# A change to a kernel

A Trainium2 kernel in Tile. Each change is traced through the code before it is run; then its result is given, and at the end why.

## The inputs

From the reference program:

~~~python
D_MODEL = 1024
BATCH = 1
SEQ = 256
DEPTH = 2
PLE_DIM = 256
D_FF = 2752
M_HEADS = 4
M_HEAD_DIM = 256
M_WIDTH = M_HEADS * M_HEAD_DIM
M_CHUNK = 64
CONV_K = 4
A_Q_HEADS = 16
A_KV_HEADS = 4
A_HEAD_DIM = 64
A_GROUP = A_Q_HEADS // A_KV_HEADS
A_WIDTH = A_Q_HEADS * A_HEAD_DIM
A_KV_WIDTH = A_KV_HEADS * A_HEAD_DIM
WINDOW = 128
A_BLOCK = 128
EPS = 1e-6
N_IN = 4 * M_WIDTH + 2 * M_HEADS + A_WIDTH + 2 * A_KV_WIDTH + 2 * D_MODEL
kernel_name = "hybrid_mlstm_swa_macaron_ple"
_drawn_inputs = setup_inputs
def setup_inputs(seed: int = 0) -> dict:
    key = jax.random.key(seed)
    ks = jax.random.split(key, 32)
    def w(k, fan_in, fan_out, scale=1.0):
        return jax.random.normal(k, (DEPTH, fan_in, fan_out), jnp.float32) * (scale * fan_in ** -0.5)
    def gain(k, n):
        return 1.0 + 0.05 * jax.random.normal(k, (DEPTH, n), jnp.float32)
    f_bias = jnp.linspace(3.0, 6.0, M_HEADS, dtype=jnp.float32)[None, :] + 0.1 * jax.random.normal(ks[10], (DEPTH, M_HEADS), jnp.float32)
    return {
        "x": jax.random.normal(ks[0], (BATCH, SEQ, D_MODEL), jnp.float32),
        "p": jax.random.normal(ks[1], (DEPTH, BATCH, SEQ, PLE_DIM), jnp.float32),
        "ffn1_norm": gain(ks[2], D_MODEL),
        "ffn1_w_gate": w(ks[3], D_MODEL, D_FF),
        "ffn1_w_up": w(ks[4], D_MODEL, D_FF),
        "ffn1_w_down": w(ks[5], D_FF, D_MODEL, 0.5),
        "mix_norm": gain(ks[6], D_MODEL),
        "w_in": w(ks[7], D_MODEL, N_IN),
        "m_conv_w": jax.random.normal(ks[8], (DEPTH, CONV_K, 2 * M_WIDTH), jnp.float32) * (CONV_K ** -0.5),
        "m_conv_b": 0.02 * jax.random.normal(ks[9], (DEPTH, 2 * M_WIDTH), jnp.float32),
        "m_igate_b": 0.1 * jax.random.normal(ks[11], (DEPTH, M_HEADS), jnp.float32),
        "m_fgate_b": f_bias,
        "m_out_norm": gain(ks[12], M_WIDTH),
        "a_q_norm": gain(ks[13], A_HEAD_DIM),
        "a_k_norm": gain(ks[14], A_HEAD_DIM),
        "a_sinks": 0.5 * jax.random.normal(ks[15], (DEPTH, A_Q_HEADS), jnp.float32),
        "w_branch_m": w(ks[16], M_WIDTH, D_MODEL),
        "w_branch_a": w(ks[17], A_WIDTH, D_MODEL),
        "w_out": w(ks[18], D_MODEL, D_MODEL, 0.5),
        "ffn2_norm": gain(ks[19], D_MODEL),
        "ffn2_w_gate": w(ks[20], D_MODEL, D_FF),
        "ffn2_w_up": w(ks[21], D_MODEL, D_FF),
        "ffn2_w_down": w(ks[22], D_FF, D_MODEL, 0.5),
        "ple_norm": gain(ks[23], D_MODEL),
        "ple_gate_w": w(ks[24], D_MODEL, D_MODEL),
        "ple_proj_w": w(ks[25], PLE_DIM, D_MODEL, 0.5),
    }
def setup_inputs(seed=0):
    import zlib
    import numpy as np
    out = dict(_drawn_inputs(seed))
    spreads = {}
    factors = {'ffn1_norm': 3.786,
     'mix_norm': 3.174,
     'm_conv_b': 46.192,
     'm_igate_b': 200.0,
     'm_out_norm': 5.676,
     'a_q_norm': 8.0,
     'a_k_norm': 8.0,
     'a_sinks': 56.852,
     'ffn2_norm': 4.157,
     'ple_norm': 37.663}
    for name, (base, spread) in spreads.items():
        noise = np.random.default_rng([zlib.crc32(name.encode()), seed]).standard_normal(out[name].shape)
        drawn = base * np.exp(spread * noise) if base else spread * noise
        out[name] = __import__('jax').numpy.asarray(drawn.astype(out[name].dtype))
    for name, factor in factors.items():
        out[name] = (out[name] * factor).astype(out[name].dtype)
    return out
~~~

## The kernel

This version passes the check below. Parts that the changes do not touch are left out, as marked.

~~~python
# ... lines 1 to 5 stand in the diff
from concourse.engine_type import EngineType
from concourse.masks import make_identity
from concourse._compat import with_exitstack
F32 = mybir.dt.float32
F32R = mybir.dt.float32r
BF16 = mybir.dt.bfloat16
AF = mybir.ActivationFunctionType
# ... lines 13 to 15 left out
P = 128
D = 1024
T = 256
NT = T // P
KT = D // P
DEPTH = 2
F = 2752
NB = 512
# ... lines 24 to 26 left out
AQ, AKV, AG, AD = 16, 4, 4, 64
EPS = 1e-6
NEG = -1e30
# ... lines 30 to 45 stand in the diff
        self.wp = pool("w", RING)
        self.slots = pool("slots", 22)
        self.gp = pool("g", 1)
        self.sc = pool("sc", 5)
        self.small = pool("small", 6)
# ... lines 51 to 73 stand in the diff
        self.advance(chain)
# ... lines 75 to 86 stand in the diff
        return self.sc.tile([P, NB], dtype, tag="sc", name=self.name(base))
    def col(self, base, n=1):
        return self.small.tile([P, n], F32, tag=f"c{n}", name=self.name(base))
    def bank(self, base):
        return self.psum.tile([P, NB], F32, tag="ps", name=self.name(base))
# ... lines 92 to 98 stand in the diff
        nc.vector.memset(self.mhalf, -0.5)
        self.h = [c.tile([P, D], F32, name=f"h{t}") for t in range(NT)]
        self.ones = c.tile([MH, P], F32, name="ones")
        nc.vector.memset(self.ones, 1.0)
        def mask(out, base, step, channel):
            nc.gpsimd.memset(out, 0.0)
            nc.gpsimd.affine_select(out=out, in_=out, compare_op=ALU.is_ge, fill=NEG, base=base,
# ... lines 106 to 111 left out
    def load(self, parts, *copies):
        self.pending.append((parts, copies))
        return parts
    def columns(self, src, p=None):
        _, k, n = src.shape
        run = QU // n
        view = lambda raw: raw[:, : k * n].rearrange("p (k n) -> p k n", k=k)
        return self.load([Part(i * n, min(run, k - i), n) for i in range(0, k, run)], (view, src))
    def unit(self, w, c0, n=NB):
        src = w[:, c0 : c0 + n].rearrange("(k p) n -> p k n", p=P)
        k = min(KT, HU // n)
        return sum((self.columns(src[:, i : i + k, :]) for i in range(0, KT, k)), [])
# ... lines 124 to 157 stand in the diff
        mm(ps, xh, wl, start=False, stop=False, **kw)
        mm(ps, xl, wh, start=False, stop=stop, **kw)
    def project(self, units, xT, base, use, apart=0):
        units = [[(sum(q.k for q in unit[:i]), part) for i, part in enumerate(unit)] for unit in units]
        todo = [(n, k0, part) for n, unit in enumerate(units) for k0, part in unit]
        cut = apart if apart > 0 else len(todo) + apart if apart < 0 else 0
        first, second = todo[:cut], todo[cut:]
        both = lambda items: [(x, t) for x in items for t in range(NT)]
        single = lambda items: [(x, t) for t in range(NT) for x in items]
        order = single(first) + both(second) if apart >= 0 else both(first) + single(second)
# ... lines 168 to 197 stand in the diff
                    mm(o, part.hi[:, k, cc], xT[0](kk), start=kk == 0 and c % 2 == 0, stop=False, **kw)
                    mm(o, part.hi[:, k, cc], xT[1](kk), start=False, stop=False, **kw)
                    mm(o, part.lo[:, k, cc], xT[0](kk), start=False, stop=kk == KT - 1, **kw)
                kk += 1
            self.drop(part)
        return ps
    def split(self, hi, lo, src):
        self.nc.scalar.copy(hi, src)
        self.nc.vector.tensor_tensor(lo, src, hi.bitcast(F32), op=ALU.subtract)
    def transposes(self, src, n):
        ps = self.bank("tp")
        for j in range(n):
            self.nc.tensor.transpose(ps[:, j * P : (j + 1) * P], src[:, j * P : (j + 1) * P], self.ident)
        return ps[:, : n * P].rearrange("p (j t) -> p j t", j=n)
    def to_T(self, src, xT, k0, t, n=4):
        ps = self.transposes(src, n)
# ... lines 214 to 224 stand in the diff
        return g
    def sumsq(self, t, n, ss):
        junk = self.scr("sq")
        self.nc.scalar.activation(junk, self.h[t][:, n * NB : (n + 1) * NB], AF.Square, scale=1.0 / 32.0,
# ... lines 229 to 246 stand in the diff
        nc, ssq, g = self.nc, {}, []
        def prepare():
            if following is not None:
                g.append(self.gain(following[0]))
                following[2]()
        def then(n, t, y):
            hv = self.h[t][:, n * NB : (n + 1) * NB]
            nc.vector.scalar_tensor_tensor(hv, y, scale, hv, op0=ALU.mult, op1=ALU.add)
            if following is None:
                nc.sync.dma_start(self.out[0, t * P : (t + 1) * P, n * NB : (n + 1) * NB], hv)
                return
            if n == 0:
# ... lines 259 to 265 stand in the diff
        prepare, then = sink
        nk = (F + P - 1) // P
        rest = F - (nk - 1) * P
        low = slice(0, rest)
        hT = self.new_T("hid", nk)
        units = [self.unit(wg, 0), self.unit(wu, 0)]
        def by_token():
            sg = {}
            def use(n, t, ps):
                if n == 0:
                    sg[t] = self.scr("sg")
# ... lines 277 to 289 stand in the diff
        def silu(ps, p=slice(0, P)):
            out = [self.scr("sg")[p, : x.shape[-1]] for x in ps]
            for o, x in zip(out, ps):
                nc.scalar.activation(o, x[p], AF.Silu)
            return out
        def by_feature(c0, n):
# ... lines 296 to 302 stand in the diff
                return lambda raw: raw[:, : KT * P].rearrange("p (k n) -> p k n", k=KT)[:, :, i * rest : (i + 1) * rest]
            unit = self.load([Part(0, KT, P)], *[(half(i), w[:, c0:].rearrange("(k p) n -> p k n", p=P))
# ... lines 305 to 311 stand in the diff
        last_features(F - rest)
        down = []
        for k0 in range(0, nk - 2, 2):
            down += self.columns(wd[k0 * P : (k0 + 2) * P, :].rearrange("(k p) n -> p k n", p=P))
        down += self.load([Part(0, 1, D), Part(D, 1, D, low)], (lambda raw: raw[:, :D], wd[(nk - 2) * P : (nk - 1) * P, :]),
                          (lambda raw: raw[low, D:], wd[(nk - 1) * P :, :]))
        def down_run():
            prepare()
# ... lines 320 to 346 stand in the diff
        prepare, then = sink
        pT = self.new_T("pT", 2)
        pp = []
        wp = self.columns(a["ple_proj_w"][l].rearrange("(k p) n -> p k n", p=P))
        wg = self.pair(a["ple_gate_w"][l], 0)
        def run():
            prepare()
            for t in range(NT):
                self.to_T(self.p[l][:, t, :], pT, 0, t, 2)
            ps = {(t, n): self.bank("pp") for t in range(NT) for n in range(2)}
            for k in range(2):
                for t in range(NT):
                    self.tick()
                    self.need(wp[k])
                    tok = slice(t * P, (t + 1) * P)
# ... lines 362 to 370 left out
            def use(n, t, ps):
                sg = self.scr("sg")
                nc.scalar.activation(sg, ps, AF.Sigmoid)
                nc.vector.tensor_tensor(sg, sg, pp[t][:, n * NB : (n + 1) * NB], op=ALU.mult)
                then(n, t, sg)
            self.project(wg, xT, "pg", use, apart=8)
        self.jobs.append(run)
    def mix(self, l, xT, sink):
        nc, a = self.nc, self.a
        w_in = a["w_in"][l]
        prepare, then = sink
        half = lambda n: slice(n * NB, (n + 1) * NB)
        att, rec = Swa(self, l), Mlstm(self, l, xT)
        ga, og, gm = [], rec.og, []
        groups = []
        def job(units, xT, base, use, before=None, **kw):
            def run():
                if before is not None:
                    before()
                self.project(units, xT, base, use, **kw)
            self.jobs.append(run)
        self.preludes[l] = lambda: (self.per_feature(l), rec.prepare(w_in), att.prepare())
        def before_q():
# ... lines 394 to 403 stand in the diff
        job(self.pair(w_in, C_V), xT, "v", rec.values)
        def gate(c0, out, gain=None, done=None):
            g = []
            def before():
                out.extend(self.slot("gate") for _ in range(NT))
                if gain is not None:
                    g.append(self.gain(gain))
            def use(n, t, ps):
                o = out[t][:, half(n)]
                nc.scalar.activation(o, ps, AF.Tanh, scale=0.5)
                if g:
                    nc.vector.scalar_tensor_tensor(o, o, 1.0, g[0][:, half(n)], op0=ALU.add, op1=ALU.mult)
                    done.add((t, n))
# ... lines 417 to 431 left out
        for hp in range(MH // 2):
            for part in range(2):
                rec.qk_job(w_in, part, hp)
# ... lines 435 to 438 left out
        mT = self.new_T("mT")
        def use_m(n, t, ps):
# ... lines 441 to 447 stand in the diff
        nc, a = self.nc, self.a
        nc_t = 2 * D // P
        rows = self.small.tile([P, P], F32, tag="rows", bufs=1, name=self.name("rows"))
# ... lines 451 to 453 left out
        for i, key in enumerate(("a_q_norm", "a_k_norm")):
# ... lines 455 to 460 left out
        ps = self.bank("tp")
# ... lines 462 to 466 left out
    def run(self, stages=None):
# ... lines 468 to 479 left out
        first = xT = self.new_T("uT")
# ... lines 481 to 483 left out
        for i, (_, block, scale, _) in enumerate(plan):
            following = None
            if i + 1 < len(plan):
                following = (plan[i + 1][0], self.new_T("uT"), lambda l=plan[i + 1][3]: self.preludes.get(l, int)())
            block(xT, self.sink(scale, following))
            xT = following and following[1]
        with self.tc.manual_schedule(engines={EngineType.PE, EngineType.Activation, EngineType.DVE}):
            self.prefetch()
            self.preludes.get(plan[0][3], int)()
            for l in range(DEPTH):
                self.p[l] = self.const.tile([P, NT, 2 * P], F32, name=f"p{l}")
                nc.sync.dma_start(self.p[l], a["p"][l, 0].rearrange("(t p) n -> p t n", p=P))
            ss = [self.col("ss", 2) for _ in range(NT)]
            for t in range(NT):
# ... lines 498 to 504 stand in the diff
                self.tick()
class Mlstm:
    def __init__(self, tr, l, xT):
# ... lines 508 to 514 stand in the diff
        nc.sync.dma_start(raw, w_in[:, C_IF : C_IF + 2 * MH].rearrange("(k p) n -> p k n", p=P))
        self.raw = raw
        self.bias = []
        for key in ("m_igate_b", "m_fgate_b"):
            b = tr.small.tile([MH, 1], F32, tag=key, bufs=2, name=tr.name(key))
            nc.sync.dma_start(b, tr.a[key][self.l][:, None])
            self.bias.append(b)
    def gate_weights(self):
        tr, nc = self.tr, self.nc
# ... lines 524 to 530 left out
        tr, nc = self.tr, self.nc
        w = self.wif
        ps = tr.bank("if")[:, :T]
# ... lines 534 to 538 left out
    def scans(self, ps):
        tr, nc = self.tr, self.nc
        G = [tr.scr("gates")[:MH].rearrange("h (r t) -> h r t", r=2) for _ in range(3)]
        I, LF, Fs, A, M, m = (G[r // 2][:, r % 2, :] for r in range(6))
        e, a0x = A, I[:, :P]
        nM = tr.small.tile([MH, T + P], F32, tag="nM", bufs=1, name=tr.name("nM"))
        nc.vector.tensor_scalar(I, ps[:MH], self.bias[0], None, op0=ALU.add)
        nc.scalar.copy(LF, ps[32 : 32 + MH])
        nc.vector.tensor_scalar(LF, LF, self.bias[1], None, op0=ALU.add)
# ... lines 548 to 554 stand in the diff
            nc.vector.tensor_tensor_scan(Fs[:, b], tr.ones, LF[:, b], 0.0, op0=ALU.mult, op1=ALU.add)
        nc.vector.tensor_tensor(A, I, Fs, op=ALU.subtract)
# ... lines 557 to 560 left out
        nc.vector.tensor_scalar(a0x, A[:, blk[0]], Fs[:, P - 1 : P], None, op0=ALU.add)
        nc.vector.tensor_scalar(nM[:, :T], M, -1.0, None, op0=ALU.mult)
# ... lines 563 to 569 stand in the diff
        self.cols = tr.small.tile([P, 5, MH], F32, tag="gcols", bufs=1, name=tr.name("gcols"))
        nc.vector.tensor_copy(self.cols, pc.rearrange("p (i h) -> p i h", i=5))
        self.em = tr.small.tile([P, NT, MH], F32, tag="em", bufs=1, name=tr.name("em"))
        nc.scalar.activation(self.em, self.cols[:, 3:5, :], AF.Exp, scale=-1.0)
    def values(self, n, t, ps):
        tr = self.tr
        if n == 0:
            for part in range(2):
                v = tr.slot("v", F32R).rearrange("p (h n) -> p h n", h=MH)
                self.nc.gpsimd.memset(v[:, :, MD : MD + 1].bitcast(F32), 1.0 - part)
                self.nc.gpsimd.memset(v[:, :, MD + 1 :].bitcast(F32), 0.0)
                self.v[t, part] = v
        s = (slice(None), slice(2 * n, 2 * n + 2), slice(0, MD))
        tr.split(self.v[t, 0][s], self.v[t, 1][s], ps.rearrange("p (h n) -> p h n", h=2))
    def qk_job(self, w_in, part, hp):
        c0 = part * D + hp * NB
        unit = self.tr.unit(w_in, c0)
        def run():
            for i, ps in enumerate(self.tr.project_T(unit, self.xT, "z")):
                self.tr.start(self.conv(ps, part, 2 * hp + i, c0 // P + 2 * i))
        self.tr.jobs.append(run)
    def conv(self, ps, part, hd, f):
        tr, nc = self.tr, self.nc
        ps = ps.rearrange("p (c t) -> p c t", c=2)
        acc = tr.scr("cv").rearrange("p (c t) -> p c t", c=2)
# ... lines 595 to 607 stand in the diff
        if part == 0:
            self.q[hd] = hl
        else:
            self.chains.append(tr.later(self.head(hd, self.q[hd], hl)))
    def decays(self):
        tr, nc = self.tr, self.nc
        N = T + P
        for hd in range(MH):
            ps = tr.bank("wt")[:, :N]
            nc.tensor.matmul(ps, tr.ident[:MH, hd : hd + 1].to_broadcast([MH, P]), self.nM, start=True, stop=False,
                             skip_group_check=True)
            for o in (slice(0, P), slice(T, N)):
                nc.tensor.matmul(ps[:, o], tr.identb, tr.mask_st, start=False, stop=True, skip_group_check=True)
            if hd % 2 == 0:
                two = tr.slot("w")[:, : 2 * N].rearrange("p (h t) -> p h t", h=2)
            w = two[:, hd % 2, :]
            for i in range(3):
# ... lines 625 to 634 stand in the diff
        first = True
        for s, tt, o in spans:
            ss = slice(s * P, (s + 1) * P)
            for c in range(2):
                for x, y in ((0, 0), (0, 1), (1, 0)):
                    nc.tensor.matmul(sp[:, o], k[x][:, c, ss], q[y][:, c, tt], start=first, stop=c == 1 and x == 1,
                                     skip_group_check=True)
                    first = False
        w = tr.scr("ws")[:, :N]
# ... lines 644 to 652 stand in the diff
            pairs = [(0, slice(0, P))] if t == 0 else [(0, slice(P, T)), (1, slice(T, N))]
            for i, (s, o) in enumerate(pairs):
                tr.mm3(num[t], pt[:, 0, o], pt[:, 1, o], v[s, 0][:, hd, :], v[s, 1][:, hd, :], i == 0,
                       i == len(pairs) - 1)
        den = {}
        for t in range(NT):
            den[t], r[t], ss[t] = tr.col("den"), tr.col("rd"), tr.col("sm")
            pd = num[t][:, MD : MD + 1]
            nc.vector.tensor_tensor(den[t], pd, self.em[:, t, hd : hd + 1], op=ALU.max)
            nc.vector.scalar_tensor_tensor(den[t], pd, -1.0, den[t], op0=ALU.mult, op1=ALU.max)
# ... lines 663 to 679 stand in the diff
    def __init__(self, tr, l):
# ... lines 681 to 687 stand in the diff
        nc.sync.dma_start(self.sink, a["a_sinks"][l][None, :].to_broadcast([P, AQ]))
    def begin(self):
        tr, nc = self.tr, self.nc
        for s in range(NT):
            v = tr.slot("vpad", F32R)[:, : 2 * NB].rearrange("p (x h d) -> p x h d", x=2, h=AKV)
            nc.gpsimd.memset(v.bitcast(F32), 0.0)
            for part in range(2):
                self.vpad[s, part] = v[:, part]
        self.kT = tr.slot("kT", F32R)[:, : 4 * T].rearrange("p (x b t) -> p x b t", x=2, b=2)
        self.nsink = tr.small.tile([P, AQ], F32, tag="nsink", bufs=2, name=tr.name("nsink"))
        nc.vector.tensor_scalar(self.nsink, self.sink, -1.0, None, op0=ALU.mult)
    def rms(self, ps, n):
        tr, nc = self.tr, self.nc
        sq, ss, r = tr.scr("sq")[:, : n * AD], tr.col("s8", 8)[:, :n], tr.col("r8", 8)[:, :n]
        nc.scalar.activation(sq, ps, AF.Square, scale=1.0 / 8.0)
        nc.vector.tensor_reduce(ss, sq.rearrange("p (h d) -> p h d", d=AD), axis=AX.X, op=ALU.add)
        nc.vector.tensor_scalar(ss, ss, EPS, None, op0=ALU.add)
        tr.power(r, ss)
        return r
    def put(self, hi, lo, src, gain):
        self.nc.scalar.mul(hi, src, gain)
        self.nc.vector.scalar_tensor_tensor(lo, src, gain, hi.bitcast(F32), op0=ALU.mult, op1=ALU.subtract)
    def keys(self, t, ps):
# ... lines 711 to 717 stand in the diff
        for g in range(2):
            v = ps[:, n:].rearrange("p (b g d) -> p b g d", g=2, d=AD)[:, :, g, :]
            o = [self.vpad[t, part].rearrange("p (b g) d -> p b g d", g=2)[:, :, g, g * AD : (g + 1) * AD]
# ... lines 721 to 732 stand in the diff
                qn.rearrange("p (j g d) -> p g j d", g=2, d=AD)[:, g],
# ... lines 734 to 750 stand in the diff
        rows = slice(g * AD, (g + 1) * AD)
        tok = slice(t * P, (t + 1) * P)
        hd = slice(4 * (2 * p + g), 4 * (2 * p + g) + 4)
        pr = tr.slot("pr")[:, : 4 * S].rearrange("p (j s) -> p j s", j=4)
        mx, den, es = tr.col("mx", 4), tr.col("dn", 4), tr.col("es", 4)
        def scores(j0):
            ps = tr.bank("sc").rearrange("p (j s) -> p j s", j=per)
            mask = tr.band[:, 2 * P - S :]
            nc.tensor.matmul(ps, tr.identb, mask[:, None, :].to_broadcast([P, per, S]), start=True, stop=False,
                             skip_group_check=True)
            for j in range(per):
                for x, y in ((0, 0), (0, 1), (1, 0)):
                    nc.tensor.matmul(ps[:, j, :], self.qT[x](4 * p + j0 + j, tok, p=rows), self.kT[rows, y, p, :S],
                                     start=False, stop=x == 1, skip_group_check=True)
            return ps
        def weights(j0, ps):
            js = slice(j0, j0 + per)
            nc.vector.tensor_reduce(mx[:, js], ps, axis=AX.X, op=ALU.max)
            nc.vector.scalar_tensor_tensor(mx[:, js], mx[:, js], -0.125, self.nsink[:, hd][:, js], op0=ALU.mult,
                                           op1=ALU.min)
            for j in range(per):
# ... lines 772 to 818 stand in the diff
_INS = ["x", "p", "ffn1_norm", "ffn1_w_gate", "ffn1_w_up", "ffn1_w_down", "mix_norm", "w_in", "m_conv_w", "m_conv_b",
        "m_igate_b", "m_fgate_b", "m_out_norm", "a_q_norm", "a_k_norm", "a_sinks", "w_branch_m", "w_branch_a",
        "w_out", "ffn2_norm", "ffn2_w_gate", "ffn2_w_up", "ffn2_w_down", "ple_norm", "ple_gate_w", "ple_proj_w"]
def kernel(**inputs):
    import numpy as np
    import concourse.bacc as bacc
    from concourse.bass_utils import run_bass_kernel_spmd
    nc = bacc.Bacc("TRN2", target_bir_lowering=False, num_devices=1)
    arrays, args = {}, {}
    for name in _INS:
        arr = np.ascontiguousarray(inputs[name])
        arrays[f"in_{name}_dram"] = arr
        args[name] = nc.dram_tensor(f"in_{name}_dram", arr.shape, mybir.dt.from_np(arr.dtype), kind="ExternalInput").ap()
# ... lines 832 to 836 left out
~~~

## The check

Each version is built for the chip and then run in the instruction-level simulator with its race detector on. The run must end, and the outputs must be finite and agree with the reference within bounds. A version can fail by a data race, a semaphore race, a deadlock, NaN or inf, wrong values, a read of memory that it has not written, or a refusal by the build. The simulator fills memory that was never written with NaN and refuses most reads of bytes that still belong to an earlier tile. Tile gives a tile its slot at its first write; tiles of one tag take their slots in the order in which the code first writes them, while other ready work may be reordered; a deadlock over slots is found when the kernel is built. The race detector takes semaphore waits and drains, with what follows from them, as order. Queue order serves between TensorE's matmuls and transposes, except in the row-tile case below; on another engine it does not order a compute instruction's write after an earlier compute instruction's read, whatever the distance. It also counts as data races, when nothing orders them, two engines on one PSUM bank and 32-partition quadrant, reads included; two matmuls from different row tiles of one tiling mode into one bank and quadrant; and two Pool instructions in which different Q7 cores both read or both write the same 16 partitions, the cores being counted from each operand's start partition. A wait on an engine's compute instruction covers its earlier compute instructions. Most reads of SBUF or PSUM bytes last written under another tensor's name are refused, padding included.

## Change 1, to the kernel above

~~~diff
--- before.py
+++ after.py
@@ -1,5 +1,6 @@
 from collections import deque
 from contextlib import ExitStack
+from math import prod
 import concourse.bass as bass
 import concourse.tile as tile
 from concourse import mybir
@@ -30,16 +31,85 @@
 RAW = 2
 RING = 8
 LATE = 4
+ACTIVE = 3
+AHEAD = 0.7
 VW = MD + 2
 SLOT = MH * VW
 C_V, C_O, C_IF, C_AQ, C_AKV, C_GM, C_GA = 2048, 3072, 4096, 4104, 5128, 5640, 6664
 class Part:
     def __init__(self, c0, k, n, p=slice(0, P)):
         self.c0, self.k, self.n, self.p = c0, k, n, p
-        self.hi = self.lo = None
+        self.hi = self.lo = self.ready = None
+class Clock:
+    COST = {"tensor": (0.0, 1 / 2400), "scalar": (0.06, 1 / 1120), "vector": (0.06, 1 / 960), "gpsimd": (1.0, 1 / 960)}
+    SYNC = 0.15
+    DMA = (2.0, 2.9)
+    def __init__(self):
+        self.t = dict.fromkeys(self.COST, 0.0)
+        self.stage, self.dma = None, 0.0
+    @property
+    def now(self):
+        return self.t["tensor"]
+    def begin(self, **ready):
+        outer = self.stage
+        self.stage = {**(outer or {}), **ready}
+        return outer
+    def end(self, outer):
+        done = self.done()
+        self.stage = outer
+        return done
+    def done(self):
+        return max((self.stage or {}).values(), default=self.now)
+    def charge(self, engine, n):
+        stage = self.stage or {}
+        others = [d for e, d in stage.items() if e != engine and (engine not in stage or e == "scalar")]
+        fixed, per = self.COST[engine]
+        start = max([self.t[engine], self.now] + others)
+        self.t[engine] = start + fixed + n * per
+        if self.stage is not None:
+            self.stage[engine] = self.t[engine] + self.SYNC
+    def wait(self, ready):
+        self.t["tensor"] = max(self.now, ready)
+    def load(self, ready):
+        latency, width = self.DMA
+        self.dma = max(self.dma, ready, self.now) + width
+        return self.dma + latency
+class Timed:
+    def __init__(self, clock, name, engine):
+        self.clock, self.name, self.engine = clock, name, engine
+    def __getattr__(self, op):
+        issue = getattr(self.engine, op)
+        def call(*args, **kw):
+            aps = [x for x in (*args, *kw.values()) if hasattr(x, "shape")]
+            size = lambda x: prod(x.shape[1:])
+            self.clock.charge(self.name, size(aps[0]) if self.name == "tensor" else max(map(size, aps)))
+            return issue(*args, **kw)
+        return call
+class Core:
+    def __init__(self, clock, nc):
+        for name in clock.COST:
+            setattr(self, name, Timed(clock, name, getattr(nc, name)))
+        self.sync = nc.sync
+class XT:
+    def __init__(self, tr, base, nk):
+        def part():
+            tiles = [tr.slot(base, F32R)[:, : 4 * T].rearrange("p (k t) -> p k t", k=4) for _ in range(0, nk, 4)]
+            return lambda k, tok=slice(0, T), n=None, p=slice(0, P): (
+                tiles[k // 4][p, k % 4, tok] if n is None else tiles[k // 4][p, k % 4 : k % 4 + n, tok])
+        self.tr, self.hi, self.lo, self.writers = tr, part(), part(), []
+    def __getitem__(self, i):
+        return (self.hi, self.lo)[i]
+    def written(self, chain, k0, n, *ts):
+        self.writers.append((chain, range(k0, k0 + n), ts))
+    def wait(self, k, *ts):
+        for chain, ks, at in self.writers:
+            if k in ks and set(at) & set(ts):
+                self.tr.finish(chain)
 class Trunk:
     def __init__(self, ctx, tc, a, out):
-        self.tc, self.nc, self.a, self.out = tc, tc.nc, a, out
+        self.tc, self.a, self.out = tc, a, out
+        self.clock = Clock()
+        self.nc = Core(self.clock, tc.nc)
         pool = lambda name, bufs, **k: ctx.enter_context(tc.tile_pool(name=name, bufs=bufs, **k))
         self.const = pool("const", 1)
         self.rawp = pool("raw", RAW)
@@ -51,23 +121,26 @@
         self.psum = pool("psum", 8, space=PSUM)
         self.n = 0
         self.jobs, self.bg = [], []
-        self.pending, self.loaded, self.live = deque(), deque(), 0
+        self.pending, self.loaded = deque(), deque()
+        self.free, self.raws = deque([0.0] * RING), deque([0.0] * RAW)
         self.consts()
     def name(self, base):
         self.n += 1
         return f"{base}{self.n}"
     def tick(self):
         for chain in list(self.bg):
-            self.advance(chain)
+            if chain[1] <= self.clock.now:
+                self.advance(chain)
         self.feed()
     def advance(self, chain):
-        chain[1] -= 1
-        if chain[1] <= 0:
-            chain[1] = next(chain[0], 0)
-            if not chain[1]:
-                self.bg.remove(chain)
+        if chain not in self.bg:
+            return
+        outer = self.clock.begin()
+        if next(chain[0], self) is self:
+            self.bg.remove(chain)
+        chain[1] = self.clock.end(outer)
     def later(self, chain):
-        self.bg.append([chain, 1])
+        self.bg.append([chain, self.clock.done()])
         return self.bg[-1]
     def start(self, chain):
         chain = self.later(chain)
@@ -75,12 +148,14 @@
         return chain
     def finish(self, chain):
         while chain in self.bg:
+            self.clock.wait(chain[1])
             self.advance(chain)
-    def defer(self, ticks, fn, *args):
+    def defer(self, fn, *args):
         def chain():
-            yield ticks
             fn(*args)
-        self.start(chain())
+            return
+            yield
+        return self.later(chain())
     def slot(self, base, dtype=F32):
         return self.slots.tile([P, SLOT], dtype, tag="S", name=self.name(base))
     def scr(self, base, dtype=F32):
@@ -92,7 +167,7 @@
     def consts(self):
         nc, c = self.nc, self.const
         self.ident = c.tile([P, P], F32, name="ident")
-        make_identity(nc, self.ident)
+        make_identity(self.tc.nc, self.ident)
         self.identb = c.tile([P, P], BF16, name="identb")
         nc.vector.tensor_copy(self.identb, self.ident)
         self.mhalf = c.tile([P, 32], F32, name="mhalf")
@@ -124,34 +199,39 @@
     def pair(self, w, c0):
         return [self.unit(w, c0), self.unit(w, c0 + NB)]
     def prefetch(self):
-        nc = self.nc
         while self.pending and len(self.loaded) < RAW:
             parts, copies = self.pending.popleft()
             raw = self.rawp.tile([P, HU], F32, tag="raw", name=self.name("raw"))
             for view, src in copies:
-                nc.sync.dma_start(view(raw), src)
-            self.loaded.append((raw, deque(parts)))
-    def feed(self):
+                self.nc.sync.dma_start(view(raw), src)
+            self.loaded.append((raw, deque(parts), self.clock.load(self.raws.popleft())))
+    def feed(self, must=False):
         self.prefetch()
-        if not self.loaded or self.live == RING:
+        clock = self.clock
+        if not self.loaded or not self.free:
             return
-        raw, parts = self.loaded[0]
+        raw, parts, arrival = self.loaded[0]
+        if not must and max(self.free[0], arrival, clock.t["scalar"] - AHEAD, clock.t["vector"] - AHEAD) > clock.now:
+            return
+        outer = clock.begin(dma=max(self.free.popleft(), arrival))
         part = parts.popleft()
-        if not parts:
-            self.loaded.popleft()
         p, w = part.p, part.k * part.n
         hi = self.wp.tile([P, QU], F32R, tag="wh", name=self.name("wh"))[:, :w]
         lo = self.wp.tile([P, QU], F32R, tag="wl", name=self.name("wl"))[:, :w]
         self.split(hi[p], lo[p], raw[p, part.c0 : part.c0 + w])
         part.hi, part.lo = (x.rearrange("p (k n) -> p k n", k=part.k) for x in (hi, lo))
-        self.live += 1
+        part.ready = clock.end(outer)
+        if not parts:
+            self.loaded.popleft()
+            self.raws.append(part.ready)
     def need(self, part):
         while part.hi is None:
-            assert self.live < RING
-            self.feed()
+            assert self.free
+            self.feed(True)
+        self.clock.wait(part.ready)
     def drop(self, part):
         part.hi = part.lo = None
-        self.live -= 1
+        self.free.append(self.clock.now)
     def mm3(self, ps, xh, xl, wh, wl, start, stop, **kw):
         mm = self.nc.tensor.matmul
         mm(ps, xh, wh, start=start, stop=False, **kw)
@@ -168,30 +248,34 @@
         uses = {id(part): NT for _, _, part in todo}
         ps = {}
         for (n, k0, part), t in order:
-            self.tick()
-            self.need(part)
             if k0 == 0:
-                ps[n, t] = self.bank(base)[:, : part.n]
+                ps[n, t] = None
             tok = slice(t * P, (t + 1) * P)
             for k in range(part.k):
                 kk = k0 + k
+                self.tick()
+                self.need(part)
+                xT.wait(kk, t)
+                if ps[n, t] is None:
+                    ps[n, t] = self.bank(base)[:, : part.n]
                 self.mm3(ps[n, t], xT[0](kk, tok), xT[1](kk, tok), part.hi[:, k, :], part.lo[:, k, :], kk == 0,
                          kk == KT - 1)
             uses[id(part)] -= 1
             if not uses[id(part)]:
                 self.drop(part)
             if kk == KT - 1:
-                use(n, t, ps[n, t])
+                self.defer(use, n, t, ps[n, t])
     def project_T(self, unit, xT, base):
         m = unit[0].n // P
         ps = [self.bank(base)[:, : min(2, m - c) * T] for c in range(0, m, 2)]
         kk = 0
         for part in unit:
-            self.need(part)
             for k in range(part.k):
                 for c in range(m):
-                    if (kk * m + c) * 3 % 12 == 0:
+                    if (kk * m + c) * 3 % 6 == 0:
                         self.tick()
+                        self.need(part)
+                        xT.wait(kk, *range(NT))
                     cc, o = slice(c * P, (c + 1) * P), ps[c // 2][:, c % 2 * T : (c % 2 + 1) * T]
                     kw = dict(skip_group_check=True)
                     mm = self.nc.tensor.matmul
@@ -214,11 +298,9 @@
         tok = slice(t * P, (t + 1) * P)
         self.split(xT[0](k0, tok, n), xT[1](k0, tok, n), ps)
     def new_T(self, base, nk=KT):
-        def part():
-            tiles = [self.slot(base, F32R)[:, : 4 * T].rearrange("p (k t) -> p k t", k=4) for _ in range(0, nk, 4)]
-            return lambda k, tok=slice(0, T), n=None, p=slice(0, P): (
-                tiles[k // 4][p, k % 4, tok] if n is None else tiles[k // 4][p, k % 4 : k % 4 + n, tok])
-        return part(), part()
+        return XT(self, base, nk)
+    def later_T(self, src, xT, k0, t, n=4):
+        xT.written(self.defer(self.to_T, src, xT, k0, t, n), k0, n, t)
     def gain(self, vec):
         g = self.gp.tile([P, D], F32, tag="g", name=self.name("g"))
         self.nc.sync.dma_start(g, vec[None, :].to_broadcast([P, D]))
@@ -229,18 +311,18 @@
                                   accum_out=ss[:, n : n + 1])
     def power(self, out, x):
         self.nc.gpsimd.tensor_tensor(out, x, self.mhalf[:, : x.shape[-1]], op=ALU.pow)
-    def norm(self, t, ss, g, xT, ticks):
+    def norm(self, t, ss, g, xT):
         nc = self.nc
         ms, r = self.col("ms"), self.col("r")
         nc.vector.scalar_tensor_tensor(ms, ss[:, 0:1], EPS, ss[:, 1:2], op0=ALU.add, op1=ALU.add)
         self.power(r, ms)
-        yield ticks[0]
+        yield
         xn = []
         for n in range(2):
             xn.append(self.scr("xn"))
             s = slice(n * NB, (n + 1) * NB)
             nc.vector.scalar_tensor_tensor(xn[n], self.h[t][:, s], r, g[:, s], op0=ALU.mult, op1=ALU.mult)
-        yield ticks[1]
+        yield
         for n in range(2):
             self.to_T(xn[n], xT, n * 4, t)
     def sink(self, scale, following):
@@ -259,7 +341,7 @@
                 ssq[t] = self.col("ss", 2)
             self.sumsq(t, n, ssq[t])
             if n == 1:
-                self.start(self.norm(t, ssq[t], g[0], following[1], (1, 2)))
+                following[1].written(self.start(self.norm(t, ssq[t], g[0], following[1])), 0, KT, t)
         return prepare, then
     def ffn(self, xT, wg, wu, wd, sink):
         nc = self.nc
@@ -277,13 +359,13 @@
                     nc.scalar.activation(sg[t], ps, AF.Silu)
                 else:
                     nc.vector.tensor_tensor(sg[t], sg[t], ps, op=ALU.mult)
-                    self.defer(2, self.to_T, sg[t], hT, 0, t)
+                    self.later_T(sg[t], hT, 0, t)
             self.project(units, xT, "gu", use, apart=6)
         self.jobs.append(by_token)
         def swiglu(pg, pu, k, p=slice(0, P)):
             for g, u in zip(pg, pu):
                 nc.vector.tensor_tensor(g, g, u, op=ALU.mult)
-            yield 1
+            yield
             for i, x in enumerate(pg):
                 n = x.shape[-1] // T
                 self.split(hT[0](k + 2 * i, n=n, p=p), hT[1](k + 2 * i, n=n, p=p), x.rearrange("p (k t) -> p k t", k=n))
@@ -296,7 +378,7 @@
             g, u = self.unit(wg, c0, n), self.unit(wu, c0, n)
             def run():
                 sg = silu(self.project_T(g, xT, "pg"))
-                self.start(swiglu(sg, self.project_T(u, xT, "pu"), c0 // P))
+                hT.written(self.start(swiglu(sg, self.project_T(u, xT, "pu"), c0 // P)), c0 // P, n // P, *range(NT))
             self.jobs.append(run)
         def last_features(c0):
             def half(i):
@@ -305,7 +387,7 @@
                                                  for i, w in enumerate((wg, wu))])
             def run():
                 ps = self.project_T(unit, xT, "gu")
-                self.start(swiglu(silu(ps, low), [x[rest:] for x in ps], nk - 1, low))
+                hT.written(self.start(swiglu(silu(ps, low), [x[rest:] for x in ps], nk - 1, low)), nk - 1, 1, *range(NT))
             self.jobs.append(run)
         for c0 in range(NB, F - rest, NB):
             by_feature(c0, min(NB, F - rest - c0))
@@ -320,27 +402,27 @@
             acc = {(t, n): self.bank("dn") for t in range(NT) for n in range(2)}
             def tile_mm(t, n, k):
                 q = down[k].p
+                hT.wait(k, t)
                 tok, s = slice(t * P, (t + 1) * P), slice(n * NB, (n + 1) * NB)
                 self.mm3(acc[t, n], hT[0](k, tok, p=q), hT[1](k, tok, p=q), down[k].hi[q, 0, s], down[k].lo[q, 0, s],
                          k == 0, k == nk - 1)
             late = nk - LATE
             for k in range(late):
                 for t in range(NT):
-                    self.tick()
-                    self.need(down[k])
                     for n in range(2):
+                        self.tick()
+                        self.need(down[k])
                         tile_mm(t, n, k)
                 self.drop(down[k])
             for t in range(NT):
                 for n in range(2):
                     for k in range(late, nk):
-                        if (k - late) % 2 == 0:
-                            self.tick()
+                        self.tick()
                         self.need(down[k])
                         tile_mm(t, n, k)
                         if (t, n) == (NT - 1, 1):
                             self.drop(down[k])
-                    then(n, t, acc[t, n])
+                    self.defer(then, n, t, acc[t, n])
         self.jobs.append(down_run)
     def ple(self, l, xT, sink):
         nc, a = self.nc, self.a
@@ -394,10 +476,10 @@
             self.feature_columns()
             rec.gate_weights()
             att.begin()
-        job(self.pair(w_in, C_AQ), xT, "q", lambda *x: self.start(att.queries(*x)), before_q, apart=6)
+        job(self.pair(w_in, C_AQ), xT, "q", lambda *x: att.inputs.append(self.start(att.queries(*x))), before_q, apart=6)
         keys = self.unit(w_in, C_AKV)
         def run():
-            self.project([keys], xT, "kv", lambda n, t, ps: self.start(att.keys(t, ps)))
+            self.project([keys], xT, "kv", lambda n, t, ps: att.inputs.append(self.start(att.keys(t, ps))))
             groups.append(self.later(att.groups(groups)))
             rec.log_gates()
         self.jobs.append(run)
@@ -441,7 +523,7 @@
             mg = self.scr("mg")
             nc.vector.scalar_tensor_tensor(mg, gm[t][:, half(n)], 1.0, ps, op0=ALU.add, op1=ALU.mult)
             nc.vector.tensor_tensor(mg, mg, ga[t][:, half(n)], op=ALU.add)
-            self.defer(2, self.to_T, mg, mT, n * 4, t)
+            self.later_T(mg, mT, n * 4, t)
         job(self.pair(a["w_branch_m"][l], 0), rec.hmT, "ym", use_m, lambda: [self.finish(c) for c in rec.chains])
         job(self.pair(a["w_out"][l], 0), mT, "yo", then, prepare, apart=-4)
     def per_feature(self, l):
@@ -498,7 +580,7 @@
                 for n in range(2):
                     self.sumsq(t, n, ss[t])
             for t in range(NT):
-                self.finish(self.later(self.norm(t, ss[t], g, first, (1, 1))))
+                first.written(self.start(self.norm(t, ss[t], g, first)), 0, KT, t)
             for run in self.jobs:
                 run()
             while self.bg:
@@ -508,7 +590,7 @@
         self.tr, self.nc, self.l, self.xT = tr, tr.nc, l, xT
         self.og, self.og_done, self.v, self.w, self.chains = [], set(), {}, [], []
         self.hmT = tr.new_T("hmT")
-        self.q, self.turn = {}, 0
+        self.q, self.begun, self.turn = {}, 0, 0
     def prepare(self, w_in):
         tr, nc = self.tr, self.nc
         raw = tr.small.tile([P, KT, 2 * MH], F32, tag="wif", bufs=1, name=tr.name("wif"))
@@ -548,7 +630,7 @@
         nc.vector.scalar_tensor_tensor(e, LF, -1.0, LF, op0=ALU.mult, op1=ALU.max)
         nc.scalar.activation(e, e, AF.Exp, scale=-1.0)
         nc.scalar.activation(e, e, AF.Ln, bias=1.0)
-        yield 2
+        yield
         nc.vector.scalar_tensor_tensor(LF, LF, 0.0, e, op0=ALU.min, op1=ALU.subtract)
         blk = [slice(b * P, (b + 1) * P) for b in range(NT)]
         for b in blk:
@@ -563,7 +645,7 @@
         nc.vector.tensor_scalar(nM[:, T:], M[:, blk[1]], -1.0, None, op0=ALU.mult)
         self.nM = nM
         rows = (A[:, blk[0]], a0x, A[:, blk[1]], m[:, blk[0]], m[:, blk[1]])
-        yield 2
+        yield
         pc = tr.bank("tp")[:, : 5 * MH]
         for i, r in enumerate(rows):
             nc.tensor.transpose(pc[:, i * MH : (i + 1) * MH], r, tr.ident[:MH, :MH])
@@ -595,13 +677,15 @@
         taps = [[tr.conv_w(k, f + c) for k in range(5)] for c in range(2)]
         for c, w in enumerate(taps):
             nc.scalar.activation(acc[:, c, :], ps[:, c, :], AF.Identity, bias=w[4], scale=w[3])
-        for s in (1, 2, 3):
-            for c, w in enumerate(taps):
+        for c, w in enumerate(taps):
+            yield
+            for s in (1, 2, 3):
                 o = acc[:, c, s:]
                 nc.vector.scalar_tensor_tensor(o, ps[:, c, : T - s], w[3 - s], o, op0=ALU.mult, op1=ALU.add)
-        yield 1
+        yield
         y = tr.scr("cy")
         nc.scalar.activation(y, acc.rearrange("p c t -> p (c t)"), AF.Silu)
+        yield
         hl = tr.slot("qk", F32R)[:, : 2 * NB].rearrange("p (x n) -> p x n", x=2)
         tr.split(hl[:, 0], hl[:, 1], y)
         hl = [hl[:, x].rearrange("p (c t) -> p c t", c=2) for x in range(2)]
@@ -625,10 +709,12 @@
                 o = slice(i * P, (i + 1) * P)
                 nc.scalar.activation(w[:, o], ps[:, o], AF.Exp, bias=self.cols[:, i, hd : hd + 1])
             self.w.append(w)
-            yield 2
+            yield
     def head(self, hd, q, k):
         tr, nc, v = self.tr, self.nc, self.v
-        yield 2
+        yield
+        while self.begun < hd or len(self.w) <= hd:
+            yield
         spans = ((0, slice(0, T), slice(0, T)), (1, slice(P, T), slice(T, T + P)))
         N = T + P
         sp = tr.bank("st")[:, :N]
@@ -644,9 +730,10 @@
         nc.vector.scalar_tensor_tensor(w, sp, 1.0 / 16.0, self.w[hd], op0=ALU.mult, op1=ALU.mult)
         pt = tr.slot("mp", F32R)[:, : 2 * N].rearrange("p (x n) -> p x n", x=2)
         tr.split(pt[:, 0], pt[:, 1], w)
-        yield 2
+        self.begun += 1
+        yield
         while self.turn < hd or any((t, hd // 2) not in self.og_done for t in range(NT)):
-            yield 1
+            yield
         num, r, ss = {}, {}, {}
         for t in range(NT):
             num[t] = tr.bank("num")[:, :VW]
@@ -663,17 +750,17 @@
             nc.vector.reciprocal(r[t], den[t])
             nc.vector.tensor_scalar(den[t], r[t], 1.0 / 16.0, None, op0=ALU.mult)
             nc.scalar.activation(tr.scr("hm")[:, :MD], num[t][:, :MD], AF.Square, scale=den[t], accum_out=ss[t])
-        yield 1
+        yield
         for t in range(NT):
             nc.vector.tensor_scalar(ss[t], ss[t], EPS, None, op0=ALU.add)
             tr.power(den[t], ss[t])
-        yield 1
+        yield
         for t in range(NT):
             nc.vector.scalar_tensor_tensor(r[t], den[t], 0.5, r[t], op0=ALU.mult, op1=ALU.mult)
             o = self.og[t][:, hd * MD : (hd + 1) * MD]
             nc.vector.scalar_tensor_tensor(o, num[t][:, :MD], r[t], o, op0=ALU.mult, op1=ALU.mult)
         self.turn += 1
-        yield 2
+        yield
         for t in range(NT):
             tr.to_T(self.og[t][:, hd * MD : (hd + 1) * MD], self.hmT, 2 * hd, t, 2)
 class Swa:
@@ -681,7 +768,7 @@
         self.tr, self.nc = tr, tr.nc
         self.l = l
         self.haT = self.qT = tr.new_T("qT")
-        self.vpad = {}
+        self.vpad, self.inputs = {}, []
     def prepare(self):
         tr, nc, a, l = self.tr, self.nc, self.tr.a, self.l
         self.sink = tr.small.tile([P, AQ], F32, tag="sink", bufs=2, name=tr.name("sink"))
@@ -711,7 +798,7 @@
         tr, nc = self.tr, self.nc
         n = AKV * AD
         r = self.rms(ps[:, :n], AKV)
-        yield 1
+        yield
         kn = tr.scr("kn")[:, :n]
         nc.vector.tensor_tensor(kn.rearrange("p (h d) -> p h d", d=AD), ps[:, :n].rearrange("p (h d) -> p h d", d=AD),
                                 r[:, :, None].to_broadcast([P, AKV, AD]), op=ALU.mult)
@@ -721,12 +808,12 @@
                  for part in range(2)]
             tr.split(o[0], o[1], v)
         tok = slice(t * P, (t + 1) * P)
-        yield 2
+        yield
         self.put(self.kT[:, 0, :, tok], self.kT[:, 1, :, tok], tr.transposes(kn, 2), tr.gk)
     def queries(self, p, t, ps):
         tr, nc = self.tr, self.nc
         r = self.rms(ps, 8)
-        yield 1
+        yield
         qn = tr.scr("qn")
         for g in range(2):
             nc.vector.tensor_tensor(
@@ -734,17 +821,19 @@
                 ps.rearrange("p (g j d) -> p g j d", g=2, d=AD)[:, g],
                 r[:, 4 * g : 4 * g + 4, None].to_broadcast([P, 4, AD]), op=ALU.mult)
         tok = slice(t * P, (t + 1) * P)
-        yield 2
+        yield
         self.put(self.qT[0](4 * p, tok, 4), self.qT[1](4 * p, tok, 4), tr.transposes(qn, 4), tr.gq)
     def groups(self, chains):
-        out = {}
-        yield 4
+        tr, acc = self.tr, {}
+        while len(self.inputs) < 3 * NT or any(c in tr.bg for c in self.inputs):
+            yield
         for t in range(NT):
             for p in range(2):
                 for g in range(2):
-                    chains.append(self.tr.start(self.group(t, p, g, out)))
-                    yield 2 + t
-    def group(self, t, p, g, out):
+                    while sum(c in tr.bg for c in chains) > ACTIVE:
+                        yield
+                    chains.append(tr.start(self.group(t, p, g, acc)))
+    def group(self, t, p, g, acc):
         tr, nc = self.tr, self.nc
         S = (t + 1) * P
         per = NB // S
@@ -772,47 +861,36 @@
                 i = j0 + j
                 nc.scalar.activation(pr[:, i, :], ps[:, j, :], AF.Exp, scale=0.125, bias=mx[:, i : i + 1],
                                      accum_out=den[:, i : i + 1])
-        def transposed(s):
-            ps = tr.bank("tp")
-            for j in range(4):
-                nc.tensor.transpose(ps[:, j * P : (j + 1) * P], pr[:, j, s * P : (s + 1) * P], tr.ident)
-            return ps
-        def parts(ps):
-            o = tr.slot("ptd", F32R)[:, : 2 * NB].rearrange("p (x n) -> p x n", x=2)
-            tr.split(o[:, 0], o[:, 1], ps)
-            return o
-        ps = {}
         for j0 in range(0, 4, per):
-            ps[j0] = scores(j0)
-            if j0:
-                weights(j0 - per, ps[j0 - per])
-            yield 1
-        weights(j0, ps[j0])
+            ps = scores(j0)
+            yield
+            weights(j0, ps)
         nc.vector.tensor_tensor(es, mx, self.sink[:, hd], op=ALU.add)
         nc.scalar.activation(es, es, AF.Exp)
-        yield 1
+        yield
         nc.vector.tensor_tensor(den, den, es, op=ALU.add)
         nc.vector.reciprocal(den, den)
         for j in range(4):
             nc.vector.tensor_scalar(pr[:, j, :], pr[:, j, :], den[:, j : j + 1], None, op0=ALU.mult)
-        yield 1
-        ps, ptd = {}, {}
+        yield
+        if (t, p) not in acc:
+            acc[t, p] = [tr.bank("ha"), 0]
+        total = 2 * (t + 1)
         for s in range(t + 1):
-            ps[s] = transposed(s)
-            if s:
-                ptd[s - 1] = parts(ps[s - 1])
-            yield 1
-        ptd[t] = parts(ps[t])
-        yield 1
-        if g == 0:
-            out[p] = tr.bank("ha")
-        for s in range(t + 1):
-            tr.mm3(out[p], self.vpad[s, 0][:, 2 * p + g, :], self.vpad[s, 1][:, 2 * p + g, :], ptd[s][:, 0],
-                   ptd[s][:, 1], g + s == 0, g == 1 and s == t)
-            yield 1
-        if g == 1:
-            tr.split(self.haT[0](4 * p, tok, 4), self.haT[1](4 * p, tok, 4),
-                     out[p].rearrange("p (j t) -> p j t", j=4))
+            ps = tr.bank("tp")
+            for j in range(4):
+                nc.tensor.transpose(ps[:, j * P : (j + 1) * P], pr[:, j, s * P : (s + 1) * P], tr.ident)
+            yield
+            ptd = tr.slot("ptd", F32R)[:, : 2 * NB].rearrange("p (x n) -> p x n", x=2)
+            tr.split(ptd[:, 0], ptd[:, 1], ps)
+            yield
+            out, n = acc[t, p]
+            acc[t, p][1] += 1
+            tr.mm3(out, self.vpad[s, 0][:, 2 * p + g, :], self.vpad[s, 1][:, 2 * p + g, :], ptd[:, 0], ptd[:, 1],
+                   n == 0, n == total - 1)
+        if n == total - 1:
+            yield
+            tr.split(self.haT[0](4 * p, tok, 4), self.haT[1](4 * p, tok, 4), out.rearrange("p (j t) -> p j t", j=4))
 @with_exitstack
 def tile_trunk(ctx: ExitStack, tc: tile.TileContext, a, out, stages=None):
     Trunk(ctx, tc, a, out).run(stages)
~~~

### Trace

Step 1. Inventory, in diff order.
- `from math import prod`, `ACTIVE = 3`, `AHEAD = 0.7`: constants.
- `Part.ready`, `Clock`, `Timed`, `Core`: a build-time timing model. `Timed` forwards each instruction unchanged.
- `XT`: the operand holder, with a list of writer chains and `wait`.
- `Trunk`: chains advance by modelled time, `defer` only queues, and `free`/`raws` replace `live`.
- `feed`, `need`, `drop`: ring `wh`/`wl` (8), raw (2).
- `project`, `project_T`: finer ticks, deferred `use`, banks named later (tag `ps`, 8).
- `norm`, `ffn`, `mix`: writers registered, `then` deferred.
- `Mlstm`: yields changed, `conv` split into more stages, `head` ordered by `begun`.
- `Swa`: `inputs` gate, at most three groups, `acc[t, p]` holding bank `ha` and a count; `pr`, `ptd` in tag `S` (22).

Step 2. Wrapper. Could `Timed` alter or break a call? `aps` collects whatever has `shape`, including keyword operands, and `return issue(*args, **kw)` passes all through. `make_identity(self.tc.nc, ...)` receives the raw object. DMA uses `self.sync = nc.sync`. No engine or operand changes here, so legality is as written at each call.

Step 3. Deferred reads of PSUM. `self.defer(use, n, t, ps[n, t])` stores ready time `clock.done()`, which outside a stage is `now`. The next `tick` therefore runs it, since `chain[1] <= self.clock.now`. In `project` the next item calls `self.tick()` before `self.bank(base)`. First trip: tick, need, wait, then bank. In the middle, when n=0 ends, t=0's use is issued before t=1's remaining k steps. The last use goes to the next tick, usually the following job's first. Order of uses is kept by `bg`, so `ssq[t]` is made at n=0 before n=1 asks for it.

Step 4. Can a consumer read xT before its writer is known? `written` for the norms happens inside the deferred `then`. The consumer does `self.tick()` and afterwards `xT.wait(kk, t)`; that tick runs `then`, which starts the norm and registers it. `wait` then calls `finish`, so splits are emitted before the matmul. In `project_T` the wait is taken at even `kk*m+c`. For m=4 this includes c=0 of each kk; for m=1 it is kk=0,2,4,6, but a norm covers `0, KT`, so kk=0 suffices. `down_run` reads hT with `hT.wait(k, t)` on every product. The writers cover k 0..3 by token, then 4..7 and so on up to 20, and 21 from `last_features`. No gap.

Step 5. Weight ring. `free` starts with eight entries; `feed` pops one and `drop` pushes one. With `apart=8` eight parts stay live until t=1, and no ninth is needed before a drop. `raws` starts with two; prefetch pops one only while `len(self.loaded) < RAW`, and each is returned when its buffer leaves `loaded`. Thus `popleft` never meets an empty queue.

Step 6. Gain tile, one buffer. In `ple`, `prepare()` requests the next gain while the preceding norm may still owe reads of the old one. Can that cycle? The DMA must wait for the old tile's release. The norm's DVE reads do not depend on that DMA. Sync is not among the manually ordered engines (`PE, Activation, DVE`), so ready weight DMAs may go ahead of it. No read precedes its data.

Step 7. Attention accumulation. `acc[t, p] = [tr.bank("ha"), 0]` is made by whichever g arrives first. For t=0, total=2: n=0 starts, n=1 stops. For t=1, total=4: n=0,1,2,3 in whatever interleaving. `acc[t, p][1] += 1` sits in the same uninterrupted stage as `mm3`, so only one product has start, and it is first on the PE queue. The zero-padded `vpad` makes every product cover all 128 partitions and 512 columns, so one start clears the whole region. The chain whose last n equals total-1 evacuates after all products. The target haT is qT, same p and tok; both groups finished their scores before their products, so nothing reads q there later.

Step 8. Row tiles. `self.kT[rows, ...]` uses row tiles 0 and 64 for g=0 and g=1. Does interleaving put both into one bank? Each group calls its own `tr.bank("sc")`, and two live tiles never share a bank. A reused bank has been read by DVE and ACT in between.

Step 9. `finish` advances only one chain, so could it spin? `groups` yields while `sum(...) > ACTIVE`; the list contains the groups chain itself, so three groups may run. If it were finished by name with three still active, it would never end. The call that finishes groups is among lines left out. Work available first: v (32 ticks of 0.64 us, about 20 us) plus a gate job of like length, plus about 20 us of PE time from the groups themselves. A t=0 group takes about 8 modelled us and a t=1 group about 14; (4*8+4*14)/3 is near 29 us. Launching should be over well before such a call. For heads, `rec.chains` is finished in order 0..3: each sees `begun` and `turn` raised by the one before.

Step 10. `self.q[hd]` in `conv`: the q conv has four advances after its start, and the k `project_T` offers sixteen ticks in about 10 us. It is present when k's conv ends. The last conv must end before `rec.chains` is scanned; the job in between is left out.

Step 11. Slots of tag `S` (22). During v: uT 4, qT 4, vpad 2, kT 1, v 4, making 15. A t=0 group holds one of pr or ptd at a time; a t=1 group holds two only in its s=0 stage. Three groups exceed five only when all three sit there together, and their six still fit in the seven left. When a gate's pair is written the base is 17, leaving five, so three groups that each hold two could close a cycle on in-order DVE/ACT. The first gate tile is written around 30 us of projection plus 20 us of group PE time, later than the estimated 35 us end of groups. Close, but the estimate leaves room.

Step 12. PSUM in the same interval: two `ha`, three `sc`/`tp`, two open projection banks, one transient: eight. In the qk phase: project_T 2, conv 2, num 2, a transient or two: at most eight with groups over. Scratch (5): scans' three `gates` plus two `kn` makes five; conv gives two acc, one or two y, one ws. Each is tight rather than over.

Step 13. Weighing. The logic of writers, start flags and order closes. What remains is possible only on an unlucky schedule: a cycle over `S` slots or banks, which is a deadlock, or a spinning `finish`, which would never end. The riskiest new access is the shared `ha` bank, closed by `n == 0` with the count raised in the same stage. The forecast is a pass, with deadlock as the main alternative.

Verdict before the run: it passes the check (chance of passing: 70 in 100).

### Result

The version deadlocked.

~~~text
DeadlockException: Deadlock detected!
Tile g813_4582 (needed by I-4583, InstDMACopy from kernel.py::306) is waiting for a slot of tag 'g' of pool 'g' (bufs=1); all of that tag's slots are held by g633_3549.
Tile raw486_2612 (needed by I-2613, InstDMACopy from kernel.py::206) is waiting for a slot of tag 'raw' of pool 'raw' (bufs=2); all of that tag's slots are held by raw427_2280, raw467_2501.
Tile es460_2445 (needed by I-2499, InstTensorTensor from kernel.py::86) is waiting for a slot of tag 'c4' of pool 'small' (bufs=6); all of that tag's slots are held by dn449_2408, dn454_2426, dn459_2444, es450_2409, es455_2427, mx458_2443.
If the tiles on a line above must be live at the same time, raise bufs= for their tag or give some of them another tag.
  line 911, in kernel: with tile.TileContext(nc, schedule_with_timeline_sim=True) as tc:
~~~

## Trying a fix

The third line is the root: `es460_2445` wants a seventh `c4` slot of six. Groups one and two hold `dn449`, `es450` and `dn454`, `es455`; group three holds `mx458`, `dn459`. The `dn` and `es` slots end only at `den` additions, reciprocals and scalings emitted later on the in-order DVE queue, behind the blocked `es460` write; `mx458` ends with that write itself. `while sum(c in tr.bg for c in chains) > ACTIVE` counts the groups chain too, so it lets three groups run, and 2+2+3 is seven. The `raw` and `g` lines likely follow from the stalled queues. One repair is to fit three groups into six slots. After the last `weights`, `mx` serves only to make `es`; computing that term in `mx` itself gives two tiles per group, keeps `ACTIVE`, and needs no space.

~~~diff
--- before.py
+++ after.py
@@ -842,5 +842,5 @@
         hd = slice(4 * (2 * p + g), 4 * (2 * p + g) + 4)
         pr = tr.slot("pr")[:, : 4 * S].rearrange("p (j s) -> p j s", j=4)
-        mx, den, es = tr.col("mx", 4), tr.col("dn", 4), tr.col("es", 4)
+        mx, den = tr.col("mx", 4), tr.col("dn", 4)
         def scores(j0):
             ps = tr.bank("sc").rearrange("p (j s) -> p j s", j=per)
@@ -866,8 +866,8 @@
             yield
             weights(j0, ps)
-        nc.vector.tensor_tensor(es, mx, self.sink[:, hd], op=ALU.add)
-        nc.scalar.activation(es, es, AF.Exp)
-        yield
-        nc.vector.tensor_tensor(den, den, es, op=ALU.add)
+        nc.vector.tensor_tensor(mx, mx, self.sink[:, hd], op=ALU.add)
+        nc.scalar.activation(mx, mx, AF.Exp)
+        yield
+        nc.vector.tensor_tensor(den, den, mx, op=ALU.add)
         nc.vector.reciprocal(den, den)
         for j in range(4):
~~~

Three active groups now need at most 3*2 = 6 slots of `c4`, and a fourth starts only after one has left `bg`, its last reads already emitted. The in-place addition waits for the exponentials that read `mx` as bias, all emitted earlier, so it closes no cycle. Values and the modelled order stay as they were. The remaining risk is a deadlock that this one hid, over tag `S`, PSUM banks or scratch, since those counts are tight. Chance of passing: 66 in 100.

The patched version passed the check.

The run confirms that `c4` was the fault and that no other deadlock stood behind it in this build; the patched version was not run on a chip. The patch cures the fault and keeps `ACTIVE` and the three groups. It gives up one overlap: the sink addition now waits for the exponentials that read `mx` as bias. Three groups fill the six slots exactly, so raising `ACTIVE` would need more.

## Why change 1 failed

A slot is freed by its tile's last use, and the emission order fixes where that use stands on an engine under `manual_schedule`. On a fixed-order engine, a waiting first write must not stand ahead of the instructions that free its slot.

The launcher starts the first three groups in one advance, with no `yield` between them, and `den` and `es` stay live across a `yield`. Before the change `yield 2 + t` spaced the launches in ticks, which likely kept a third group from reaching this stage early.

On a chip. The build stops while the instructions are being ordered, so no program exists and nothing reaches a chip.

The trace in hindsight. The gap lies in steps 11 and 12. They count tag `S`, PSUM banks and scratch, but no step counts `small`. Step 9 had already found the needed number, "three groups may run". The printed line with three `col(..., 4)` calls, set against `pool("small", 6)`, was the cue, and the `yield` after `nc.scalar.activation(es, es, AF.Exp)` shows two columns per group still live when another group may be advanced.

Step 11 used time estimates to keep the groups apart from the gate tiles in tag `S`. Step 13 then said that what remained was possible only on an unlucky schedule, and that is false for `c4`. With three groups launched in one advance, their meeting at this stage is the natural case. The time estimates were no substitute for a count of live tiles in every tag.

Step 13 did name deadlock as the main alternative, but over `S` slots or banks, beside a spinning `finish`. The message names none of those. The patched version leaves those parts unchanged and passes, so none stopped its build.

Step 6 asked whether the gain tile can close a cycle. The message does list `g`, but likely as a follower of the vector engine's stop.

To carry over. When a change lets several chains run at once instead of spacing their starts, multiply the live tiles of every pool tag by that number, small column tags included. Compare each with its `bufs`, and check whether the instruction that frees a slot stands behind the one that waits for it on a fixed-order engine.
